# A change to a kernel

A Trainium2 kernel in raw Bass. Each change is traced through the code before it is run; then its result is given, and at the end why.

## The inputs

From the reference program:

~~~python
D_MODEL = 1024
BATCH = 1
SEQ = 512
DEPTH = 1
DEC_BATCH = 8
DEC_SEQ = 1
PAST_LEN = 1024
PAGE_SIZE = 128
SSD_EXPAND = 2
D_INNER = SSD_EXPAND * D_MODEL
SSD_HEAD_DIM = 64
SSD_HEADS = D_INNER // SSD_HEAD_DIM
SSD_GROUPS = 4
SSD_STATE = 128
CONV_W = 4
CONV_DIM = D_INNER + 2 * SSD_GROUPS * SSD_STATE
SSD_CHUNK = 128
DT_MIN = 0.001
DT_MAX = 0.1
N_HEADS = 16
N_KV_HEADS = 4
HEAD_DIM = 64
ATTN_WIDTH = N_HEADS * HEAD_DIM
KV_WIDTH = N_KV_HEADS * HEAD_DIM
IDX_HEADS = 8
IDX_DIM = 64
IDX_SCALE = (IDX_HEADS ** -0.5) * (IDX_DIM ** -0.5)
TOPK_MAX = 256
ROPE_THETA = 10000.0
Q_BLOCK = 128
D_FF = ((8 * D_MODEL // 3 + 255) // 256) * 256
EPS = 1e-6
IN_SIZES = (D_INNER, CONV_DIM, SSD_HEADS, ATTN_WIDTH, KV_WIDTH, KV_WIDTH,
            IDX_HEADS * IDX_DIM, IDX_DIM, IDX_HEADS, D_MODEL, D_MODEL)
N_IN = sum(IN_SIZES)
kernel_name = "hybrid_ssd_dsa_gated_decoder_step"
~~~

The reference program's inputs, by name, type and shape:

~~~text
x_prompt: float32 [1, 512, 1024]
x_sample: float32 [8, 1, 1024]
cache_k: float32 [1, 80, 128, 4, 64]
cache_v: float32 [1, 80, 128, 4, 64]
cache_idx_k: float32 [1, 80, 128, 64]
state_ssm: float32 [1, 8, 32, 64, 128]
state_conv: float32 [1, 8, 3, 3072]
page_table: int32 [8, 8]
g_mix_pre: float32 [1, 1024]
w_in: float32 [1, 1024, 9320]
g_idx_k: float32 [1, 64]
b_idx_k: float32 [1, 64]
conv_w: float32 [1, 4, 3072]
conv_b: float32 [1, 3072]
dt_bias: float32 [1, 32]
a_log: float32 [1, 32]
d_skip: float32 [1, 32]
g_ssd: float32 [1, 2048]
w_ssd_out: float32 [1, 2048, 1024]
w_attn_out: float32 [1, 1024, 1024]
w_o: float32 [1, 1024, 1024]
g_mix_post: float32 [1, 1024]
g_ffn_pre: float32 [1, 1024]
w_gate_up: float32 [1, 1024, 5632]
w_down: float32 [1, 2816, 1024]
g_ffn_post: float32 [1, 1024]
~~~

## The kernel

This version passes the check below. Parts that the changes do not touch are left out, as marked.

~~~python
from contextlib import ExitStack
import concourse.bass as bass
import numpy as np
from concourse import mybir
F32 = mybir.dt.float32
F32R = mybir.dt.float32r
I32 = mybir.dt.int32
ALU = mybir.AluOpType
ACT = mybir.ActivationFunctionType
AX_X = mybir.AxisListType.X
P = 128
D = 1024
TP = 512
NS = 8
T = TP + NS
HB = T // 2
NBLK = TP // P
KD = D // P
PAST, PAGE = 1024, 128
NPG = PAST // PAGE
DI = 2 * D
HS, HDS, GS, NST = 32, 64, 4, 128
RH = HS // GS
CW = 4
CD = DI + 2 * GS * NST
NX = DI // P
NC = CD // P
NH, NKV, HD = 16, 4, 64
AW, KW = NH * HD, NKV * HD
NQ = AW // P
IH, IDM = 8, 64
NI = IH * IDM // P
# ... lines 33 to 41 left out
C_Z = 0
# ... lines 43 to 49 left out
C_GA = C_KI + IDM + IH
C_GB = C_GA + D
NMISC = IDM + IH + HS
U_T, U_Q, U_X, U_Z, U_G = 0, 5, 5 + NI + NQ, 5 + NI + NQ + NC, 5 + NI + NQ + NC + NX
U_SO = U_G + 2 * KD
# ... lines 55 to 61 left out
O_Q = O_T + 5
O_X = O_Q + NI + NQ
O_Z = O_X + NC
O_G = O_Z + NX
O_SO = O_G + 2 * KD
O_AO = O_SO + KD
O_WO = O_AO + KD
O_GU = O_WO + KD
O_DN = O_GU + 2 * NF
# ... lines 71 to 76 stand in the diff
K_SINT = K_COST + T
K_COSK = K_SINT + T
# ... lines 79 to 109 left out
class Core:
    def __init__(self, nc, ctx):
        base = nc.sbuf_base + (-nc.sbuf_base) % 64
        def at(name, shape, offset, dtype=F32):
            return nc.alloc_sbuf_tensor_at(name, [P] + shape, dtype, offset=base + offset)
# ... lines 115 to 124 left out
        self.prm = small("prm", 168)
        self.bcp = small("bcp", 224)
        self.rst = small("rst", T)
# ... lines 128 to 150 left out
        self.msks = small("msks", 72)
        self.sct = small("sct", 72)
        self.eps = small("eps", 1)
# ... lines 154 to 158 left out
        self.cumt = small("cumt", P)
        self.rss = at("rss", [32], offset)
# ... lines 161 to 164 left out
        r1 = offset + (-offset) % 64
        r2 = r1 + 33280
        r3 = r2 + 33280
        r5 = r3 + 16640
        r4 = r5 + 22720
        r8 = r4 + 24960
# ... lines 171 to 183 left out
        self.xbc = at("xbc", [NC, T], r2)
# ... lines 185 to 218 left out
        self.zst = at("zst", [T], r5 + 15520)
        self.ddb = at("ddb", [NS * 2 * HS], r5 + 15520)
        self.cbm = at("cbm", [P], r5 + 8320)
        self.btok = at("btok", [P], r5 + 8832)
        self.fin = at("fin", [4, P], r5 + 18720)
# ... lines 224 to 227 left out
        self.sy = at("sy", [512], r8 + 20608)
        self.yt = at("yt", [512], r8 + 22656)
# ... lines 230 to 241 stand in the diff
        self.yal = at("yal", [NQ, T], r4 + 8320, F32R)
        self.mh = at("mh", [KD, T], r8, F32R)
        self.ml = at("ml", [KD, T], r8 + 16640, F32R)
        self.osq = at("osq", [2, T], r1)
        self.osq2 = at("osq2", [2, T], r1 + 4160)
        self.ot = at("ot", [KD, T], r3)
        self.x1 = at("x1", [KD, T], r4 + 8320)
        self.ftmp = at("ftmp", [2, T], r1 + 8320)
        self.fh = at("fh", [KD, T], r8, F32R)
        self.fl = at("fl", [KD, T], r8 + 16640, F32R)
        self.ah = at("ah", [NF, T], r1, F32R)
# ... lines 253 to 258 left out
        self.ps = ctx.enter_context(nc.psum_tensor("psum", [P, 8, 512], F32))
class Sems:
    def __init__(self, nc, ctx):
        def sem(name):
            return ctx.enter_context(nc.semaphore(name))
# ... lines 264 to 267 left out
        self.bounce_in = sem("bounce_in")
        self.bounce_out = sem("bounce_out")
        self.btok_made = sem("btok_made")
# ... lines 271 to 274 left out
        self.cbm_made = sem("cbm_made")
# ... lines 276 to 294 left out
        self.g_out = sem("g_out")
        self.gsq_ready = sem("gsq_ready")
        self.gss_done = sem("gss_done")
        self.gstd_made = sem("gstd_made")
        self.h_made = sem("h_made")
        self.hd_made = sem("hd_made")
        self.hi_half_made = sem("hi_half_made")
        self.hi_made = sem("hi_made")
        self.hn_made = sem("hn_made")
        self.hst_copied = sem("hst_copied")
# ... lines 305 to 325 left out
        self.lo_half_made = sem("lo_half_made")
# ... lines 327 to 329 left out
        self.msks_made = sem("msks_made")
        self.mskt_done = sem("mskt_done")
# ... lines 332 to 347 left out
        self.raw_in1 = sem("raw_in1")
# ... lines 349 to 354 stand in the diff
        self.sdd_made = sem("sdd_made")
# ... lines 356 to 358 left out
        self.split_done = sem("split_done")
# ... lines 360 to 375 left out
        self.tmp_made = sem("tmp_made")
        self.tot_made = sem("tot_made")
# ... lines 378 to 383 stand in the diff
        self.v_in3 = sem("v_in3")
# ... lines 385 to 403 left out
        self.ysh_made = sem("ysh_made")
# ... lines 405 to 415 left out
def program(nc, io):
    with ExitStack() as ctx:
        k, s = Core(nc, ctx), Sems(nc, ctx)
        raw_in, psum_free = (s.raw_in0, s.raw_in1), (s.psum_free0, s.psum_free1)
# ... lines 420 to 422 left out
        ps, ST, YHT, YL, KP, VP = k.ps, k.ST, k.YHT, k.YL, k.KP, k.VP
        cache_k, cache_v = (io[n].rearrange("l n t g d -> l n t (g d)") for n in ("cache_k", "cache_v"))
        ident = k.cst[:, K_ID:K_ID + P]
# ... lines 426 to 437 left out
        d_g = dram("scratch_gates", (2 * KD, P, T))
        block = ctx.enter_context(nc.Block())
        def pair(o):
            return ps[:, 2 * (o % 2):2 * (o % 2) + 2, 0:HB]
        def halves(ap):
            return ap.rearrange("p (a n) -> p a n", a=2)
# ... lines 444 to 446 left out
        def load_pages(eng, b, dst, cache, sem, parts=(0, 1)):
# ... lines 448 to 452 left out
        def h_hi(t):
            return k.hh[:, t, :]
        def h_lo(t):
            return k.hl[:, t, :]
        def y_hi(t):
            return YHT[t // 4][:, t % 4, :]
        def y_lo(t):
            return YL[t // 4][:, t % 4, :]
        @block.sync
        def _(sp):
            def load(slot, src, cols=P, first=0, nk=KD):
                sp.dma_start(k.raw[:, slot, 0:nk, first:first + cols], src).then_inc(raw_in[slot], 16)
            def unit(u, src, **kw):
                if u >= 2:
                    sp.wait_ge(s.split_done, u - 1)
                load(u % 2, src, **kw)
# ... lines 469 to 471 left out
            def unit_source(u):
                if u >= U_WO:
                    return w_o[:, :, (u - U_WO) * P:(u - U_WO + 1) * P]
                if u >= U_AO:
                    return w_ao[:, :, (u - U_AO) * P:(u - U_AO + 1) * P]
                if u >= U_SO:
                    m, half = (u - U_SO) // 2, (u - U_SO) % 2
                    return w_so[:, KD * half:KD * (half + 1), m * P:(m + 1) * P]
                first, u0 = (C_GA, U_G) if u >= U_G else (C_Z, U_Z)
                return w_in[:, :, first + (u - u0) * P:first + (u - u0 + 1) * P]
            def tile_out(o):
                sp.wait_ge(psum_free[o % 2], o // 2 + 1)
# ... lines 484 to 590 left out
            sp.wait_ge(s.z_out, 16 * NX)
# ... lines 592 to 597 left out
            def store_last_state(g):
                sp.wait_ge(s.hst_copied, g + 1)
# ... lines 600 to 621 stand in the diff
            sp.wait_ge(s.zm_made, GS)
            sp.wait_ge(s.yd_done, GS * NBLK)
# ... lines 624 to 626 left out
            for n in range(2 * KD):
                unit(U_SO + n + 2, unit_source(U_SO + n + 2))
# ... lines 629 to 632 left out
                elif n < 8:
                    if n == 6:
                        sp.wait_ge(s.lo_half_made, L_Y + 4 * GS)
# ... lines 636 to 727 left out
        def _(pe):
            def free(o, i=0):
                pe.wait_ge(psum_free[o % 2], o // 2 + i)
            def mm3(out, ah, al, bh, bl, n, first=True, last=True, ready=None):
                for q, (a, b) in enumerate(((ah, bh), (ah, bl), (al, bh))):
                    for t in range(n):
                        if ready is not None and q < 2:
                            pe.wait_ge((s.hi_half_made, s.lo_half_made)[q], ready + t + 1)
                        mm = pe.matmul(out, a(t), b(t), start=first and q == 0 and t == 0, stop=last and q == 2 and t == n - 1)
                return mm
            def unit(slot, o, xh, xl, n=KD, k0=0, hs=(0, 1), first=True, last=True, cols=P, ready=None):
                for h in hs:
                    mm = mm3(ps[0:cols, 2 * (o % 2) + h, 0:HB], lambda t: k.wh[:, slot, t, 0:cols], lambda t: k.wl[:, slot, t, 0:cols],
                             lambda t: xh(k0 + t)[:, h * HB:(h + 1) * HB], lambda t: xl(k0 + t)[:, h * HB:(h + 1) * HB], n, first, last, ready if h == hs[0] else None)
                return mm
            pe.wait_ge(s.x_in, 16 * 6)
            def square_sum(m, src, before=0):
                pe.wait_ge(s.sq_ready, before + m + 1)
                for h in range(2):
                    mm = pe.matmul(ps[:, 5 + h, 0:HB], ones, src[:, m % 2, h * HB:(h + 1) * HB], start=(m == 0), stop=(m == KD - 1))
# ... lines 748 to 779 left out
            for u in range(5):
                free(O_T + u)
                pe.wait_ge(s.split_done, u + 1)
                unit(u % 2, O_T + u, h_hi, h_lo, cols=P if u else NMISC, ready=None if u else 0).then_inc(s.unit_done, 1)
                if u >= 1:
                    turn(u - 1)
            def query_unit(j, i):
                pe.wait_ge(psum_free[(O_Q + j) % 2], (O_Q + j) // 2 + i)
                pe.wait_ge(s.split_done, U_Q + j + 1 + 2 * i)
                unit((U_Q + j) % 2, O_Q + j, h_hi, h_lo).then_inc(s.unit_done, 1)
            def rotate(j, i):
                pe.wait_ge(psum_free[(O_Q + j) % 2], (O_Q + j) // 2 + 1 + i)
                pe.wait_ge(s.rot_free, 2 * i + j + 1)
                for h in range(2):
                    mm = pe.matmul(ps[:, 5 + h, 0:HB], rot, k.qraw[:, j, h * HB:(h + 1) * HB], start=True, stop=True)
                mm.then_inc(s.rot_done, 1)
# ... lines 796 to 809 left out
            for g in range(NKV + 1):
                if g >= 2:
                    pe.wait_ge(s.kt_copied, g - 1)
                for b in range(5):
                    rows, bank = (P, 4 + 2 * (g % 2)) if b < 4 else (NS, 5 + 2 * (g % 2))
# ... lines 815 to 820 stand in the diff
            for b in range(NS):
                if b == 0:
                    pe.wait_ge(s.idx_in, 16 * NPG * NS)
                if b >= 2:
                    pe.wait_ge(s.ipg_copied, b - 1)
                for q in range(NPG // 2):
                    tr = pe.transpose(ps[:, 4 + b % 2, q * P:(q + 1) * P], k.ipg[:, b, 2 * q:2 * q + 2, :].rearrange("p g d -> p (g d)"), ident)
                tr.then_inc(s.ipg_done, 1)
                pe.wait_ge(s.ipg_copied, b + 1)
                for q in range(NPG // 2):
                    mm = pe.matmul(ps[:, 6, (b * NPG + 2 * q) * IH:(b * NPG + 2 * q + 2) * IH], k.kit[:, b % 2, q, :], qsi[:, b, :], start=True, stop=True)
                mm.then_inc(s.dot_done, 1)
# ... lines 833 to 844 stand in the diff
            pe.wait_ge(s.cum_made, 2)
            n = 0
            for qb in range(1, NBLK):
                for h in range(IH):
                    if n >= 4:
                        pe.wait_ge(s.rel_made, n - 3)
                    f = 64 * (h % 2)
# ... lines 852 to 869 stand in the diff
                    pe.wait_ge(s.rel_made, n)
                if g >= 2:
                    pe.wait_ge(s.tail_copied, g - 1)
                for q in range(4):
                    tr = pe.transpose(ps[0:CW - 1 + NS, 4 + g % 2, q * P:(q + 1) * P], k.tail[:, 4 * g + q, :], ident)
                tr.then_inc(s.tail_done, 1)
            pe.wait_ge(s.conv_made, NC)
            for g in range(2 * GS):
                tr = pe.transpose(ps[0:NS, 6 + g // 4, g % 4 * P:(g % 4 + 1) * P], k.xbc[:, NX + g, TP:T], ident)
# ... lines 879 to 886 left out
            for i in range(NBLK * NKV):
                qb, g = i // NKV, i % NKV
                kq = (qb + 1) * P
                u, o = U_Z + i, O_Z + i
# ... lines 891 to 905 stand in the diff
                        mm = pe.matmul(ps[:, 4, r * HD:(r + 1) * HD], k.pt[:, r, t * P:(t + 1) * P], k.vtok[:, t, g * HD:(g + 1) * HD],
                                       start=(t == 0), stop=(t == qb))
                mm.then_inc(s.av_done, 1)
# ... lines 909 to 911 left out
                for q in range(2):
                    tr = pe.transpose(ps[:, 5, q * P:(q + 1) * P], k.yat[:, q * P:(q + 1) * P], ident)
# ... lines 914 to 918 left out
            def y_turn(st):
                pe.wait_ge(s.sy_made, st + 1)
                for q in range(4):
                    tr = pe.transpose(ps[:, 6, q * P:(q + 1) * P], k.sy[:, q * P:(q + 1) * P], ident)
                tr.then_inc(s.syt_done, 1)
            def group_end(g):
                for q in range(4):
                    pe.wait_ge(s.gsq_ready, 4 * g + q + 1)
                    pe.matmul(ps[:, 7, :], ones, k.gsq[:, q % 2, :], start=(q == 0), stop=(q == 3)).then_inc(s.gss_done, 1)
            def state_turn(g):
                pe.wait_ge(s.h_made, 4 * g + 4)
# ... lines 930 to 939 stand in the diff
                else:
                    pe.wait_ge(s.cbm_made, st)
                    pe.wait_ge(s.btok_made, st)
                    pe.wait_ge(s.h_made, st)
                pe.matmul(ps[:, 4, 0:P], k.xbc[:, NX + g, cc], k.xbc[:, NX + GS + g, cc], start=True, stop=True)
                pe.transpose(ps[:, 4, P:2 * P], k.xbc[:, NX + g, cc], ident).then_inc(s.cb_done, 1)
                for q in range(4):
                    tr = pe.transpose(ps[:, 5, q * P:(q + 1) * P], k.xbc[:, 4 * g + q, cc], ident)
                tr.then_inc(s.sxt_done, 1)
# ... lines 949 to 962 stand in the diff
                    pe.wait_ge(s.h_made, st)
                    pe.matmul(ps[:, 6, :], k.xbc[:, NX + GS + g, cc], k.hst[:], start=True, stop=True).then_inc(s.yo_done, 1)
                pe.wait_ge(s.btok_made, st + 1)
# ... lines 966 to 970 left out
                if g >= 1 and c == 0:
                    pe.wait_ge(s.hst_copied, g)
                if g >= 1 and c == 1:
                    pe.wait_ge(s.gstd_made, g)
                for r in range(RH):
                    mm = pe.matmul(ps[:, 7, r * HDS:(r + 1) * HDS], k.cb[:, st % 2, r * P:(r + 1) * P], k.xdt[:, r * HDS:(r + 1) * HDS], start=True, stop=True)
# ... lines 977 to 992 stand in the diff
            qsm = k.qsm[:].rearrange("p (a b h) -> p a b h", a=2, b=NS)
            pr = k.lg[:].rearrange("p (b e h) -> p b e h", b=NS, h=NH)
# ... lines 995 to 1001 stand in the diff
                        if q == 0:
                            pe.wait_ge(s.lg_copied, b)
                    for e in range(4):
                        n = 4 * q + e
                        tr = pe.transpose(ps[:, 4 + q, e * P:(e + 1) * P], KP[b % 2][:, n // 2, n % 2 * P:(n % 2 + 1) * P], ident)
                    tr.then_inc(s.kst_done, 1)
            def row_logits(b):
                pe.wait_ge(s.kst_copied, 4 * (b + 1))
                for g in range(NPG):
                    for a in range(2):
                        mm = pe.matmul(ps[:, 4, g * NH + 8 * a:g * NH + 8 * a + 8], k.kst[:, 2 * g + a, :], qsm[:, a, b, :], start=True, stop=True)
                mm.then_inc(s.lg_done, 1)
            def row_values(b):
                pe.wait_ge(v_in[b % 5], 16 * NPG * (1 + b // 5))
                for a in range(2):
                    out = ps[:, 4, (a * NS + b) * 8:(a * NS + b + 1) * 8]
                    for g in range(NPG):
                        pe.matmul(out, VP[b % 5][:, g, a * P:(a + 1) * P], pr[:, b, g, 8 * a:8 * a + 8], start=(g == 0), stop=False)
                    mm = pe.matmul(out, k.vsn[0:NS, a * P:(a + 1) * P], pr[0:NS, b, NPG, 8 * a:8 * a + 8], start=False, stop=True)
                mm.then_inc(s.sv_done, 1)
            for n in range(2 * KD):
# ... lines 1023 to 1025 left out
                if n % 2 == 0:
                    free(o)
                pe.wait_ge(s.split_done, U_SO + n + 1)
                unit((U_SO + n) % 2, o, y_hi, y_lo, k0=KD * (n % 2), first=n % 2 == 0, last=n % 2 == 1).then_inc(s.unit_done, 1)
                if n < NS:
                    row_logits(n)
                if n == NS - 1:
                    pe.wait_ge(s.kst_copied, 4 * NS)
                    for a in range(2):
                        mm = pe.matmul(ps[0:NS, 5, a * 64:(a + 1) * 64], k.kts[:, a * NS:(a + 1) * NS], k.qsm[:, a * 64:(a + 1) * 64], start=True, stop=True)
                    mm.then_inc(s.lg_step_t, 1)
# ... lines 1037 to 1053 stand in the diff
                for m in range(n):
                    units(m)
# ... lines 1056 to 1058 left out
            def wo_tile(m):
                free(O_WO + m)
                pe.wait_ge(s.split_done, U_WO + m + 1)
                unit((U_WO + m) % 2, O_WO + m, lambda t: k.mh[:, t, :], lambda t: k.ml[:, t, :], ready=None if m else L_M).then_inc(s.unit_done, 1)
# ... lines 1063 to 1067 left out
            pe.wait_ge(s.lo_half_made, L_AH + NF)
            def dn_tile(m):
                free(O_DN + m)
                k0 = 0
                for q, nk in enumerate(DN_K):
                    u = U_DN + 3 * m + q
                    pe.wait_ge(s.split_done, u + 1)
                    unit(u % 2, O_DN + m, lambda t: k.ah[:, t, :], lambda t: k.al[:, t, :], n=nk, k0=k0, first=(q == 0), last=(q == 2)).then_inc(s.unit_done, 1)
# ... lines 1076 to 1087 left out
        def _(act):
            def run(out, src, func, scale=1.0, bias=0.0, **kw):
                return act.activation(out, src, func, bias=bias, scale=scale, **kw)
            def copy(out, src):
                return act.activation(out, src, ACT.Copy)
# ... lines 1093 to 1211 left out
            for j in range(2):
                copy(k.bcs[0:NS, j * 512:(j + 1) * 512], ps[0:NS, 6 + j, :]).then_inc(s.tail_copied, 1)
            for j in range(2):
                act.wait_ge(tail_out[j], 32 * (NC // 8))
            for i in range(NBLK * NKV):
# ... lines 1217 to 1219 left out
                for r in range(4):
                    run(k.sb[:, r, 0:kq], k.sb[:, r, 0:kq], ACT.Exp, scale=SM_SCALE, bias=k.nb[:, r:r + 1], accum_out=k.sm[:, r:r + 1]).then_inc(s.p_made, 1)
                for r in range(4):
                    act.wait_ge(s.pt_done, 4 * i + r + 1)
                    copy(k.pt[:, r, 0:kq], ps[:, 4 + r, 0:kq]).then_inc(s.pt_copied, 1)
# ... lines 1225 to 1229 left out
                act.wait_ge(s.unit_done, U_Z + i + 1)
                if i >= 1:
                    act.wait_ge(s.z_out, 16 * i)
                run(halves(k.zst[:]), pair(O_Z + i), ACT.Tanh, scale=0.5).then_inc(s.zt_made, 1)
                act.wait_ge(s.yt_done, i + 1)
                copy(k.qall[:, NI + 2 * g:NI + 2 * g + 2, qb * P:(qb + 1) * P],
                     ps[:, 5, 0:2 * P].rearrange("p (q t) -> p q t", q=2)).then_inc(s.yt_copied, 1)
            def squares(g):
                act.wait_ge(s.zm_made, g + 1)
                if g >= 1:
                    act.wait_ge(s.lo_half_made, L_Y + 4 * g)
                for q in range(4):
                    if q >= 2:
                        act.wait_ge(s.gss_done, 4 * g + q - 1)
# ... lines 1244 to 1251 stand in the diff
                act.wait_ge(s.hst_done, g + 1)
                if g >= 1:
# ... lines 1254 to 1261 stand in the diff
                if st >= 1:
                    act.wait_ge(s.cs_done, st)
                copy(k.btok[:], ps[:, 4, P:2 * P]).then_inc(s.btok_made, 1)
                act.wait_ge(s.seg_made, st + 1)
# ... lines 1266 to 1288 stand in the diff
                for q in range(4):
                    act.wait_ge(s.kst_done, 4 * b + q + 1)
                    if b >= 1:
                        act.wait_ge(s.lg_done, b)
                    copy(k.kst[:, 4 * q:4 * q + 4, :].rearrange("p e t -> p (e t)"), ps[:, 4 + q, :]).then_inc(s.kst_copied, 1)
                if 1 <= b <= 6:
                    load_pages(act, (b - 1) // 2 * 2 + 3, KP[1], cache_k, page_in[1], parts=((b - 1) % 2,))
                if b == NS - 1:
                    load_pages(act, 1, VP[1], cache_v, v_in[1])
            act.wait_ge(s.lg_step_v, 4)
            run(k.lg[:], k.lg[:], ACT.Exp, scale=SM_SCALE).then_inc(s.lge_made, 1)
# ... lines 1300 to 1305 left out
            for m in range(NQ):
                copy(k.yah[:, m, :], k.qall[:, NI + m, :]).then_inc(s.hi_half_made, 1)
            for m in range(KD):
                act.wait_ge(s.mix_made, m + 1)
                run(k.mh[:, m, :], k.mix[:, m, :], ACT.Copy, scale=0.5).then_inc(s.hi_half_made, 1)
            def out_squares(m, o, last_unit, out, sq, before):
                act.wait_ge(s.unit_done, last_unit)
                copy(halves(out[:, m, :]), pair(o)).then_inc(psum_free[o % 2], 1)
                act.wait_ge(psum_free[o % 2], o // 2 + 1)
                if m >= 2:
                    act.wait_ge(s.ss_done, before + m - 1)
                run(sq[:, m % 2, :], out[:, m, :], ACT.Square).then_inc(s.sq_ready, 1)
# ... lines 1318 to 1347 left out
        def _(dve):
            count = [0]
            def step(ins):
                count[0] += 1
                ins.then_inc(s.dve_step, 1)
                dve.wait_ge(s.dve_step, count[0])
            tt, ts, stt = dve.tensor_tensor, dve.tensor_scalar, dve.scalar_tensor_tensor
# ... lines 1355 to 1365 left out
            def norm_split(n, src, gain, rstd, tmp, hi, lo, tmp_made, hi_made, lo_made, n0=0):
                def scaled(m):
                    stt(tmp[:, m % 2, :], src(m), gain(m), rstd, ALU.mult, ALU.mult).then_inc(tmp_made, 1)
                scaled(0)
                for m in range(n):
                    if m + 1 < n:
                        if m >= 1:
                            dve.wait_ge(lo_made, n0 + m)
                        scaled(m + 1)
                    dve.wait_ge(hi_made, n0 + m + 1)
                    tt(lo(m), tmp[:, m % 2, :], hi(m).bitcast(F32), ALU.subtract).then_inc(lo_made, 1)
# ... lines 1377 to 1579 left out
            for i in range(NBLK * NKV):
# ... lines 1581 to 1608 left out
                stt(halves(k.zst[:]), halves(k.zst[:]), 1.0, pair(O_Z + i), ALU.add, ALU.mult).then_inc(psum_free[(O_Z + i) % 2], 1)
# ... lines 1610 to 1614 left out
            step(tt(by_tile(k.ysq), xs_s, k.dcol[:].unsqueeze(2).to_broadcast([P, NX, NS]), ALU.mult))
            tt(xs_s, by_tile(k.ysq), by_tile(k.ysm), ALU.add).then_inc(s.ysm_made, 1)
            dve.wait_ge(s.ysm_made, 1)
# ... lines 1618 to 1624 stand in the diff
                    hc = slice(c * HS + g * RH, c * HS + (g + 1) * RH)
                    cb = k.cb[:, st % 2, :]
                    dve.wait_ge(cb_in[st % 2], 16 * (st // 2 + 1))
                    for r in range(RH):
                        cs = k.cum[:, hc.start + r:hc.start + r + 1]
                        ins = ts(cb[:, r * P:(r + 1) * P], cb[:, r * P:(r + 1) * P], cs, cs, ALU.min, ALU.subtract)
# ... lines 1631 to 1634 left out
                    tt(k.cbm[:], ps[:, 4, 0:P], k.cst[:, K_UT:K_UT + P], ALU.mult).then_inc(s.cbm_made, 1)
# ... lines 1636 to 1640 left out
                    dve.wait_ge(s.cbm_made, st + 1)
# ... lines 1642 to 1644 left out
                if 1 <= st <= GS * NBLK:
                    pg, pc = (st - 1) // NBLK, (st - 1) % NBLK
# ... lines 1647 to 1651 left out
                    ins.then_inc(s.u_made, 1)
                    if pc == NBLK - 1:
                        dve.wait_ge(s.u_made, st)
                        dve.wait_ge(s.z_in, 16 * (pg + 1))
                        us = k.xbc[:, 4 * pg:4 * pg + 4, :]
                        stt(us, us, 0.5, k.zg[:], ALU.mult, ALU.mult).then_inc(s.zm_made, 1)
                if st < GS * NBLK:
# ... lines 1659 to 1668 left out
                    else:
                        dve.wait_ge(s.cs_done, st + 1)
                        if g >= 1:
                            dve.wait_ge(s.hst_done, g)
# ... lines 1673 to 1692 stand in the diff
                ins = tt(YL[g][:, :, TP:T], sl, YHT[g][:, :, TP:T].bitcast(F32), ALU.subtract)
            ins.then_inc(s.ysplit_done, 1)
            lg = k.lg[:].rearrange("p (b e h) -> p b e h", b=NS, h=NH)
            dve.memset(lg[:, :, NPG, :], NEG).then_inc(s.lg_step_v, 1)
            msk = k.msks[:].rearrange("p (b e) -> p b e", b=NS)
            dve.wait_ge(s.msks_made, 1)
            own = k.cst[0:NS, K_DGN:K_DGN + NS].unsqueeze(2).to_broadcast([NS, NS, NH])
            new = lg[0:NS, :, NPG, :]
            bh = lambda t: t.rearrange("p (b h) -> p b h", b=NS)
            for n in range(2 * KD):
                if n < NS:
                    dve.wait_ge(s.lg_done, n + 1)
                    tt(lg[:, n, 0:NPG, :], ps[:, 4, 0:P].rearrange("p (e h) -> p e h", h=NH), msk[:, n, 0:NPG].unsqueeze(2).to_broadcast([P, NPG, NH]),
                       ALU.add).then_inc(s.lg_copied, 1)
                if n == NS - 1:
# ... lines 1708 to 1711 left out
                    step(tt(new, new, msk[0:NS, :, NPG].unsqueeze(2).to_broadcast([NS, NS, NH]), ALU.add))
                    dve.wait_ge(s.lg_copied, NS)
                    dve.tensor_reduce(bh(k.mxb[:]), k.lg[:].rearrange("p (b e h) -> p b h e", b=NS, h=NH), AX_X, ALU.max).then_inc(s.lg_step_v, 1)
                if n == NS:
# ... lines 1716 to 1727 stand in the diff
                    m, o = n // 2, O_SO + n // 2
                    dve.wait_ge(s.unit_done, U_SO + n + 1)
                    dve.wait_ge(g_in[m % 4], 16 * (m // 4 + 1))
                    stt(halves(k.mix[:, m, :]), halves(k.gl[:, m % 4, :]), 1.0, pair(o), ALU.add, ALU.mult).then_inc(psum_free[o % 2], 1)
# ... lines 1732 to 1740 left out
            for m in range(NQ):
                dve.wait_ge(s.hi_half_made, L_A + m + 1)
                tt(k.yal[:, m, :], k.qall[:, NI + m, :], k.yah[:, m, :].bitcast(F32), ALU.subtract).then_inc(s.lo_half_made, 1)
            for m in range(KD):
                o = O_AO + m
                dve.wait_ge(s.unit_done, U_AO + m + 1)
                dve.wait_ge(g_in[m % 4], 16 * ((KD + m) // 4 + 1))
                gl = k.gl[:, (KD + m) % 4, :]
                stt(halves(gl), halves(gl), 1.0, pair(o), ALU.add, ALU.mult).then_inc(psum_free[o % 2], 1)
                dve.wait_ge(psum_free[o % 2], o // 2 + 1)
                tt(k.mix[:, m, :], k.mix[:, m, :], gl, ALU.add).then_inc(s.mix_made, 1)
                dve.wait_ge(s.hi_half_made, L_M + m + 1)
                stt(k.ml[:, m, :], k.mix[:, m, :], 0.5, k.mh[:, m, :].bitcast(F32), ALU.mult, ALU.subtract).then_inc(s.lo_half_made, 1)
            dve.wait_ge(s.std_made, 2)
            step(dve.reciprocal(k.rst[:], k.rst[:]))
            dve.wait_ge(s.bounce_in, 4 * 16)
# ... lines 1757 to 1798 left out
~~~

## The check

Each version is built for the chip and then run in the instruction-level simulator with its race detector on. The run must end, and the outputs must be finite and agree with the reference within bounds. A version can fail by a data race, a semaphore race, a deadlock, NaN or inf, wrong values, a read of memory that it has not written, or a refusal by the build. The simulator fills memory that was never written with NaN and refuses most reads of bytes that still belong to an earlier tile. The race detector takes semaphore waits and drains, with what follows from them, as order. Queue order serves between TensorE's matmuls and transposes, except in the row-tile case below; on another engine it does not order a compute instruction's write after an earlier compute instruction's read, whatever the distance. It also counts as data races, when nothing orders them, two engines on one PSUM bank and 32-partition quadrant, reads included; two matmuls from different row tiles of one tiling mode into one bank and quadrant; and two Pool instructions in which different Q7 cores both read or both write the same 16 partitions, the cores being counted from each operand's start partition. A wait on an engine's compute instruction covers its earlier compute instructions. Most reads of SBUF or PSUM bytes last written under another tensor's name are refused, padding included.

## Change 1, to the kernel above

~~~diff
--- before.py
+++ after.py
@@ -71,6 +71,8 @@
 L_Y, L_A, L_M, L_F, L_AH = KD, KD + NX, KD + NX + NQ, 2 * KD + NX + NQ, 3 * KD + NX + NQ
 N_Y, N_F = KD, KD + NX
 Q_O, Q_X, Q_D = KD, 2 * KD, 3 * KD
+STEP_UNIT = {st: n for n, st in enumerate([st for st in range(GS * NBLK) if st > 1 and st % NBLK != 1], 2)}
+BEFORE, AFTER = (0, 1), tuple(range(2 + len(STEP_UNIT), 2 * KD))
 DN_K = (8, 8, NF - 16)
 K_ID, K_ONE, K_UT, K_ROT, K_CAUS = 0, P, 2 * P, 3 * P, 4 * P
 K_COST = 5 * P
@@ -230,12 +232,12 @@
         self.hst = at("hst", [512], r8 + 24704)
         self.gsq = at("gsq", [2, 512], r8 + 26752)
         self.gst = at("gst", [T], r8 + 30848)
-        self.YHT = [at("y_hi%d" % g, [4, T], off, F32R) for g, off in enumerate((r5, r4, r5 + 10400, r1))]
+        self.YHT = [at("y_hi%d" % g, [4, T], off, F32R) for g, off in enumerate((r5, r4, r5 + 10400, r3 + 8320))]
         self.YL = [at("y_lo%d" % g, [4, T], r2 + 8320 * g, F32R) for g in range(GS)]
         self.kst = at("kst", [16, P], r8)
         self.lg = at("lg", [NS * (NPG + 1) * NH], r8 + 16384)
         self.KP = [at("kpg%d" % n, [NPG, KW], off) for n, off in enumerate((r8 + 8192, r3))]
-        self.VP = [at("vpg%d" % n, [NPG, KW], off) for n, off in enumerate((r8 + 20992, r3 + 8192, r8 + 8192, r3, r8))]
+        self.VP = [at("vpg%d" % n, [NPG, KW], off) for n, off in enumerate((r8 + 20992, r1, r8 + 8192, r3, r8))]
         self.mix = at("mix", [KD, T], r1 + 8320)
         self.gl = at("gl", [4, T], r1 + 24960)
         self.yah = at("yah", [NQ, T], r3, F32R)
@@ -349,6 +351,7 @@
         self.rel_made = sem("rel_made")
         self.rot_done = sem("rot_done")
         self.rot_free = sem("rot_free")
+        self.rss_made = sem("rss_made")
         self.sct_copied = sem("sct_copied")
         self.sct_done = sem("sct_done")
         self.sct_made = sem("sct_made")
@@ -378,6 +381,7 @@
         self.u_made = sem("u_made")
         self.unit_done = sem("unit_done")
         self.usq_made = sem("usq_made")
+        self.uss_done = sem("uss_done")
         self.v_in0 = sem("v_in0")
         self.v_in1 = sem("v_in1")
         self.v_in2 = sem("v_in2")
@@ -600,22 +604,29 @@
                 sp.dma_start(ssm_prompt[g], k.fin[:]).then_inc(s.fin_out, 16)
             load_cum(0)
             sp.dma_start(k.cumt[0:72, :], d_sm.rearrange("b (e t) -> (b e) t", t=P)).then_inc(s.bounce_in, 16)
+            def gate_out(n):
+                unit(U_G + n + 2, unit_source(U_G + n + 2))
+                tile_out(O_G + n)
+                sp.dma_start(d_g[n], k.gst[:]).then_inc(s.g_out, 16)
+            for n in BEFORE:
+                gate_out(n)
             for st in range(GS * NBLK):
                 g, c = st // NBLK, st % NBLK
                 if st + 1 < GS * NBLK:
                     if st >= 1:
                         sp.wait_ge(s.yd_done, st)
                     load_cum(st + 1)
-                unit(U_G + st + 2, unit_source(U_G + st + 2))
                 if c == 0 and g >= 1:
                     store_last_state(g - 1)
                 if c == 1:
                     if g >= 1:
                         sp.wait_ge(s.zm_made, g)
                     load_z(g)
-                tile_out(O_G + st)
-                sp.dma_start(d_g[st], k.gst[:]).then_inc(s.g_out, 16)
+                if st in STEP_UNIT:
+                    gate_out(STEP_UNIT[st])
             store_last_state(GS - 1)
+            for n in AFTER:
+                gate_out(n)
             def load_gate(n):
                 sp.dma_start(k.gl[:, n % 4, :], d_g[n]).then_inc(g_in[n % 4], 16)
             sp.wait_ge(s.g_out, 16 * 2 * KD)
@@ -815,6 +826,10 @@
                     src = (k.kdup[0:rows, b, g] if g < NKV else k.kln[0:rows, b]).rearrange("p c d -> p (c d)")
                     tr = pe.transpose(ps[:, bank, b % 4 * P:b % 4 * P + rows], src, ident[0:rows, 0:rows])
                 tr.then_inc(s.kt_done, 1)
+            def channel_unit(j):
+                free(O_X + j)
+                pe.wait_ge(s.split_done, U_X + j + 1)
+                unit((U_X + j) % 2, O_X + j, h_hi, h_lo).then_inc(s.unit_done, 1)
             pe.wait_ge(s.kt_copied, NKV + 1)
             pe.wait_ge(s.qsi_made, 1)
             qsi = k.qsi[:].rearrange("p (b n) -> p b n", b=NS)
@@ -833,12 +848,14 @@
             pe.matmul(ps[0:NS, 7, 0:NS * IH], k.kid[0:64, TP:T], qsi[0:64, :, 0:IH], start=True, stop=True).then_inc(s.dot_done, 1)
             pe.wait_ge(s.wid_made, 1)
             pe.matmul(ps[:, 4, 0:NS * IH], k.cst[0:NS, K_ONE:K_ONE + P], k.wid[0:NS, :], start=True, stop=True).then_inc(s.wib_done, 1)
+            channel_unit(0)
             pe.wait_ge(s.sct_made, 1)
             pe.transpose(ps[0:72, 5, 0:P], k.sct[:], ident).then_inc(s.sct_done, 1)
             pe.wait_ge(s.dt_step_v, 3)
             pe.wait_ge(s.wib_copied, 1)
             pe.matmul(ps[:, 4, 0:P], k.cst[:, K_UT:K_UT + P], k.dta[:, 0:P], start=True, stop=True)
             pe.matmul(ps[:, 4, P:2 * P], ones, k.dta[:, 0:P], start=True, stop=True).then_inc(s.cum_done, 1)
+            channel_unit(1)
             pe.wait_ge(s.cum_made, 1)
             pe.wait_ge(s.sct_copied, 1)
             pe.transpose(ps[:, 5, 0:P], k.cum[:], ident).then_inc(s.cum_done, 1)
@@ -852,18 +869,21 @@
                     pe.matmul(ps[:, 4 + n % 4, 0:(qb + 1) * P], k.qall[f:f + 64, h // 2, qb * P:(qb + 1) * P], k.kid[f:f + 64, 0:(qb + 1) * P],
                               start=True, stop=True).then_inc(s.isc_done, 1)
                     n += 1
-            def projections(u0, o0, n, xh, xl, ready=None):
+            def projections(u0, o0, n, xh, xl, ready=None, begun=0):
                 if ready is not None:
                     for j in range(2):
                         free(o0 + j)
                         pe.wait_ge(s.split_done, u0 + j + 1)
                         unit((u0 + j) % 2, o0 + j, xh, xl, ready=None if j else ready).then_inc(s.unit_done, 1)
-                with pe.Fori(0 if ready is None else 1, n // 2) as i:
+                with pe.Fori(begun if ready is None else 1, n // 2) as i:
                     for j in range(2):
                         pe.wait_ge(psum_free[(o0 + j) % 2], (o0 + j) // 2 + i)
                         pe.wait_ge(s.split_done, u0 + j + 1 + 2 * i)
                         unit((u0 + j) % 2, o0 + j, xh, xl).then_inc(s.unit_done, 1)
-            projections(U_X, O_X, NC, h_hi, h_lo)
+            projections(U_X, O_X, NC, h_hi, h_lo, begun=1)
+            free(O_Z)
+            pe.wait_ge(s.split_done, U_Z + 1)
+            unit(U_Z % 2, O_Z, h_hi, h_lo).then_inc(s.unit_done, 1)
             for g in range(NC // 4):
                 if g == 0:
                     pe.wait_ge(s.tail_made, NC)
@@ -891,15 +911,17 @@
                 if i == 0:
                     pe.wait_ge(s.tail_copied, NC // 4 + 2)
                     logits(0, (2, 3, 0, 1))
-                free(o)
-                pe.wait_ge(s.split_done, u + 1)
-                unit(u % 2, o, h_hi, h_lo, hs=(0,))
+                if i >= 1:
+                    free(o)
+                    pe.wait_ge(s.split_done, u + 1)
+                    unit(u % 2, o, h_hi, h_lo, hs=(0,))
                 for r in range(4):
                     pe.wait_ge(s.p_made, 4 * i + r + 1)
                     for t in range(qb + 1):
                         tr = pe.transpose(ps[:, 4 + r, t * P:(t + 1) * P], k.sb[:, r, t * P:(t + 1) * P], ident)
                     tr.then_inc(s.pt_done, 1)
-                unit(u % 2, o, h_hi, h_lo, hs=(1,)).then_inc(s.unit_done, 1)
+                if i >= 1:
+                    unit(u % 2, o, h_hi, h_lo, hs=(1,)).then_inc(s.unit_done, 1)
                 pe.wait_ge(s.pt_copied, 4 * (i + 1))
                 for r in range(4):
                     for t in range(qb + 1):
@@ -930,10 +952,26 @@
                 for q in range(4):
                     tr = pe.transpose(ps[:, 7, q * P:(q + 1) * P], k.hst[:, q * P:(q + 1) * P], ident)
                 tr.then_inc(s.hst_done, 1)
+            def gate_unit(n, hs=(0, 1)):
+                u, o = U_G + n, O_G + n
+                if hs[0] == 0:
+                    free(o)
+                    pe.wait_ge(s.split_done, u + 1)
+                mm = unit(u % 2, o, h_hi, h_lo, hs=hs)
+                if hs[-1] == 1:
+                    mm.then_inc(s.unit_done, 1)
+            for n in BEFORE:
+                gate_unit(n)
             for st in range(GS * NBLK):
                 g, c = st // NBLK, st % NBLK
                 cc = slice(c * P, (c + 1) * P)
-                u, o = U_G + st, O_G + st
+                n = STEP_UNIT.get(st)
+                if st == 2:
+                    pe.wait_ge(s.bounce_in, 3 * 16)
+                    pe.wait_ge(s.cbm_made, st)
+                    pe.wait_ge(s.btok_made, st)
+                    pe.transpose(ps[:, 4, 0:72], k.cumt[0:72, :], ident[0:72, 0:72]).then_inc(s.mskt_done, 1)
+                    pe.wait_ge(s.msks_made, 1)
                 if st == 0:
                     pe.wait_ge(s.yt_copied, NBLK * NKV)
                     pe.wait_ge(s.ysm_made, 1)
@@ -949,14 +987,14 @@
                 if st >= 1 and c == 0:
                     pe.wait_ge(s.sy_made, st)
                     state_turn(g - 1)
-                free(o)
-                pe.wait_ge(s.split_done, u + 1)
-                unit(u % 2, o, h_hi, h_lo, hs=(0,))
+                if n is not None:
+                    gate_unit(n, hs=(0,))
                 if st >= 1:
                     y_turn(st - 1)
                 if g >= 1 and c == 1:
                     group_end(g - 1)
-                unit(u % 2, o, h_hi, h_lo, hs=(1,)).then_inc(s.unit_done, 1)
+                if n is not None:
+                    gate_unit(n, hs=(1,))
                 if st >= 1:
                     pe.wait_ge(s.u_made, st)
                 if c > 0:
@@ -977,16 +1015,16 @@
                 mm.then_inc(s.yd_done, 1)
             y_turn(GS * NBLK - 1)
             state_turn(GS - 1)
-            pe.wait_ge(s.hst_copied, GS)
-            group_end(GS - 1)
+            gate_unit(AFTER[0])
             pe.wait_ge(s.usq_made, 1)
-            pe.wait_ge(s.u_made, GS * NBLK)
             for g in range(GS):
                 for q in range(4):
                     mm = pe.matmul(ps[:, 4, g * NS:(g + 1) * NS], ones, k.ysq[:, (4 * g + q) * NS:(4 * g + q + 1) * NS], start=(q == 0), stop=(q == 3))
-            mm.then_inc(s.gss_done, 1)
-            pe.wait_ge(s.bounce_in, 3 * 16)
-            pe.transpose(ps[:, 5, 0:72], k.cumt[0:72, :], ident[0:72, 0:72]).then_inc(s.mskt_done, 1)
+            mm.then_inc(s.uss_done, 1)
+            pe.wait_ge(s.hst_copied, GS)
+            group_end(GS - 1)
+            for n in AFTER[1:]:
+                gate_unit(n)
             pe.wait_ge(s.qsm_made, 1)
             pe.wait_ge(s.ysplit_done, 1)
             pe.wait_ge(s.msks_made, 1)
@@ -995,7 +1033,8 @@
             def row_keys(b):
                 pe.wait_ge(page_in[b % 2], 16 * NPG * (b // 2 + 1))
                 if b == 0:
-                    pe.wait_ge(s.gstd_made, GS + 1)
+                    pe.wait_ge(s.gstd_made, GS)
+                    pe.wait_ge(s.rss_made, 1)
                 for q in range(4):
                     if b:
                         pe.wait_ge(s.kst_copied, 4 * (b - 1) + q + 1)
@@ -1037,17 +1076,15 @@
                 if n == NS:
                     pe.wait_ge(s.lg_step_v, 2)
                     pe.transpose(ps[:, 6, 0:P], k.mxb[:], ident).then_inc(s.lg_step_t, 1)
+                if n == NS + 1:
                     pe.wait_ge(s.lg_step_v, 3)
                     pe.matmul(ps[:, 7, 0:P], ones, k.dgm[:], start=True, stop=True).then_inc(s.lg_step_t, 1)
-                if n == NS + 1:
+                if n == NS + 2:
                     pe.wait_ge(s.lg_step_v, 5)
                     pe.matmul(ps[:, 6, 0:P], ones, k.mxb[:], start=True, stop=True).then_inc(s.lg_step_t, 1)
-                if n == NS + 2:
                     pe.wait_ge(s.lg_copied, NS)
-                    row_values(0)
-                    row_values(1)
-                if n >= NS + 3:
-                    row_values(n - NS - 1)
+                for b in {NS + 3: (0, 1), NS + 4: (2, 3), NS + 5: (4,), NS + 6: (5,), NS + 7: (6,)}.get(n, ()):
+                    row_values(b)
             row_values(NS - 1)
             projections(U_AO, O_AO, KD, lambda t: k.yah[:, t, :], lambda t: k.yal[:, t, :], ready=L_A)
             def project_and_square(n, units, src, before):
@@ -1244,8 +1281,8 @@
                     run(k.gsq[:, q % 2, :], k.xbc[:, 4 * g + q, 0:TP], ACT.Square).then_inc(s.gsq_ready, 1)
                 act.wait_ge(s.gss_done, 4 * g + 4)
                 run(k.rst[:, 0:TP], ps[:, 7, :], ACT.Sqrt, scale=1.0 / 512, bias=k.eps[:]).then_inc(s.gstd_made, 1)
-            def group_hi(g):
-                for m in range(4):
+            def group_hi(g, half):
+                for m in (2 * half, 2 * half + 1):
                     act.wait_ge(s.tmp_made, N_Y + 4 * g + m + 1)
                     copy(y_hi(4 * g + m)[:, 0:TP], k.gsq[:, m % 2, :]).then_inc(s.hi_half_made, 1)
             def last_state(g):
@@ -1254,8 +1291,18 @@
                     act.wait_ge(s.fin_out, 16 * g)
                 copy(k.fin[:].rearrange("p q n -> p (q n)"), ps[:, 7, :]).then_inc(s.hst_copied, 1)
             act.wait_ge(s.state_out, 16 * NBLK * NKV)
+            def gate(n):
+                act.wait_ge(s.unit_done, U_G + n + 1)
+                if n >= 1:
+                    act.wait_ge(s.g_out, 16 * n)
+                run(halves(k.gst[:]), pair(O_G + n), ACT.Tanh, scale=0.5).then_inc(psum_free[(O_G + n) % 2], 1)
+            for n in BEFORE:
+                gate(n)
             for st in range(GS * NBLK):
                 g, c = st // NBLK, st % NBLK
+                if st == 2:
+                    act.wait_ge(s.mskt_done, 1)
+                    copy(k.msks[:], ps[:, 4, 0:72]).then_inc(s.msks_made, 1)
                 if g >= 1 and c == 0:
                     last_state(g - 1)
                 act.wait_ge(s.cbm_made, st + 1)
@@ -1266,23 +1313,23 @@
                 run(k.cb[:, st % 2, :], k.cb[:, st % 2, :], ACT.Exp).then_inc(s.dec_made, 1)
                 if g >= 1 and c == 1:
                     squares(g - 1)
-                act.wait_ge(s.unit_done, U_G + st + 1)
-                if st >= 1:
-                    act.wait_ge(s.g_out, 16 * st)
-                run(halves(k.gst[:]), pair(O_G + st), ACT.Tanh, scale=0.5).then_inc(psum_free[(O_G + st) % 2], 1)
-                if g >= 1 and c == 1:
-                    group_hi(g - 1)
+                if g >= 1 and c >= 2:
+                    group_hi(g - 1, c - 2)
+                if st in STEP_UNIT:
+                    gate(STEP_UNIT[st])
             last_state(GS - 1)
+            gate(AFTER[0])
+            act.wait_ge(s.uss_done, 1)
+            run(k.rss[:], ps[:, 4, 0:32], ACT.Sqrt, scale=1.0 / 512, bias=k.eps[:]).then_inc(s.rss_made, 1)
             squares(GS - 1)
-            group_hi(GS - 1)
-            act.wait_ge(s.gss_done, NX + 1)
-            run(k.rss[:], ps[:, 4, 0:32], ACT.Sqrt, scale=1.0 / 512, bias=k.eps[:]).then_inc(s.gstd_made, 1)
             act.wait_ge(s.yss_made, 1)
             for g in range(GS):
                 ins = copy(YHT[g][:, :, TP:T], k.ysq[:, 32 * g:32 * g + 32].rearrange("p (q b) -> p q b", q=4))
             ins.then_inc(s.ysh_made, 1)
-            act.wait_ge(s.mskt_done, 1)
-            copy(k.msks[:], ps[:, 5, 0:72]).then_inc(s.msks_made, 1)
+            for half in range(2):
+                group_hi(GS - 1, half)
+            for n in AFTER[1:]:
+                gate(n)
             act.wait_ge(s.yd_done, GS * NBLK)
             load_pages(act, 1, KP[1], cache_k, page_in[1])
             for b in range(NS):
@@ -1618,7 +1665,25 @@
             dve.wait_ge(s.bounce_out, 5 * 16)
             heads = lambda t: t.unsqueeze(2).to_broadcast([P, RH, HDS])
             by_head = lambda t: t.rearrange("p (r d) -> p r d", r=RH)
-            for st in range(GS * NBLK + 2):
+            def norm_step(g, c):
+                def low(m):
+                    n = L_Y + 4 * g + m + 1
+                    dve.wait_ge(s.hi_half_made, n)
+                    tt(y_lo(4 * g + m)[:, 0:TP], k.gsq[:, m % 2, :], y_hi(4 * g + m)[:, 0:TP].bitcast(F32), ALU.subtract).then_inc(s.lo_half_made, 1)
+                def scaled(m):
+                    stt(k.gsq[:, m % 2, :], k.xbc[:, 4 * g + m, 0:TP], k.prm[:, P + 4 * g + m:P + 4 * g + m + 1], k.rst[:, 0:TP], ALU.mult, ALU.mult).then_inc(s.tmp_made, 1)
+                if c == 1:
+                    dve.wait_ge(s.gstd_made, g + 1)
+                    step(dve.reciprocal(k.rst[:, 0:TP], k.rst[:, 0:TP]))
+                if c >= 2:
+                    for m in (2 * c - 4, 2 * c - 3):
+                        low(m)
+                if c == 2:
+                    dve.wait_ge(s.lo_half_made, L_Y + 4 * g + 2)
+                if c in (1, 2):
+                    for m in (2 * c - 2, 2 * c - 1):
+                        scaled(m)
+            for st in range(GS * NBLK + 1):
                 g, c = st // NBLK, st % NBLK
                 cc = slice(c * P, (c + 1) * P)
                 if st < GS * NBLK:
@@ -1673,20 +1738,19 @@
                         dve.tensor_copy(k.hst[:], ps[:, 5, :]).then_inc(s.h_made, 1)
                         dve.wait_ge(s.yd_done, st + 1)
                         dve.tensor_copy(k.sy[:], ps[:, 7, :]).then_inc(s.sy_made, 1)
-                if st >= 5 and c == 1:
-                    pg = g - 1
-                    dve.wait_ge(s.gstd_made, pg + 1)
-                    step(dve.reciprocal(k.rst[:, 0:TP], k.rst[:, 0:TP]))
-                    norm_split(4, lambda m: k.xbc[:, 4 * pg + m, 0:TP], lambda m: k.prm[:, P + 4 * pg + m:P + 4 * pg + m + 1], k.rst[:, 0:TP], k.gsq,
-                               lambda m: y_hi(4 * pg + m)[:, 0:TP], lambda m: y_lo(4 * pg + m)[:, 0:TP], s.tmp_made, s.hi_half_made, s.lo_half_made, n0=L_Y + 4 * pg)
+                pg = g - 1
+                if pg >= 0 and st < GS * NBLK:
+                    norm_step(pg, c)
             dve.wait_ge(s.zm_made, GS)
             tt(by_tile(k.ysq), xs_s, xs_s, ALU.mult).then_inc(s.usq_made, 1)
-            dve.wait_ge(s.gstd_made, GS + 1)
+            dve.wait_ge(s.rss_made, 1)
             step(dve.reciprocal(k.rss[:], k.rss[:]))
             by_group = lambda t: t.rearrange("p (g q b) -> p g q b", g=GS, q=4)
             step(tt(by_tile(k.ysq), xs_s, k.prm[:, P:P + NX].unsqueeze(2).to_broadcast([P, NX, NS]), ALU.mult))
             tt(by_group(k.ysq[:]), by_group(k.ysq[:]), k.rss[:].rearrange("p (g b) -> p g b", g=GS).unsqueeze(2).to_broadcast([P, GS, 4, NS]),
                ALU.mult).then_inc(s.yss_made, 1)
+            for c in (1, 2, 3):
+                norm_step(GS - 1, c)
             dve.wait_ge(s.ysh_made, 1)
             for g in range(GS):
                 sl = by_tile(k.ysq)[:, 4 * g:4 * g + 4, :]
@@ -1716,12 +1780,13 @@
                     dve.wait_ge(s.lg_step_t, 2)
                     step(dve.tensor_reduce(k.thr[:, 5:6], ps[:, 6, 0:P], AX_X, ALU.max))
                     ts(k.dgm[:], ident, k.thr[:, 5:6], None, ALU.mult).then_inc(s.lg_step_v, 1)
+                if n == NS + 1:
                     dve.wait_ge(s.lg_step_t, 3)
                     step(dve.tensor_copy(k.mxb[:], ps[:, 7, 0:P]))
                     tt(lg, lg, bh(k.mxb[:]).unsqueeze(2).to_broadcast([P, NS, NPG + 1, NH]), ALU.subtract).then_inc(s.lg_step_v, 1)
                     dve.wait_ge(s.lge_made, 1)
                     dve.tensor_reduce(bh(k.mxb[:]), k.lg[:].rearrange("p (b e h) -> p b h e", b=NS, h=NH), AX_X, ALU.add).then_inc(s.lg_step_v, 1)
-                if n == NS + 1:
+                if n == NS + 2:
                     dve.wait_ge(s.lg_step_t, 4)
                     step(dve.reciprocal(k.rsb[:], ps[:, 6, 0:P]))
                 if n % 2 == 1:
~~~

### Trace

1. Hunks in order.
- Constants `STEP_UNIT`, `BEFORE`, `AFTER`.
- `YHT[3]` moves from r1 to r3+8320, and `VP[1]` from r3+8192 to r1.
- New semaphores `rss_made` and `uss_done`.
- SP: `gate_out` before, inside and after the st loop.
- PE: `channel_unit(0)` and `(1)` early, `begun=1`, Z unit 0 moved before the tail transposes, attention units only for i>=1.
- PE state loop: `gate_unit`, and the mask transpose at st 2 in bank 4.
- PE end: `uss_done` matmuls in bank 4, then `group_end(3)`, then the last gates. Some of the softmax and value steps shift by one unit.
- Act: `gate`, `group_hi` in halves, `rss_made`, `msks` copy at st 2.
- DVE: `norm_step` spread over c=1,2,3, loop one trip shorter, softmax split over n=8,9,10.

2. Gate numbering. The st values with st>1 and st%4!=1 are 2,3,4,6,7,8,10,11,12,14,15, eleven of them, mapped to n=2..12. `AFTER` = 13,14,15. With `BEFORE` all 16 gates run once, in order, on SP, PE and Act. SP in `gate_out(n)` loads unit U_G+n+2, so PE's unit 14 comes from `gate_out(12)` at st 15, and n=14,15 prefetch the first two SO units. The count is complete.

3. Can gates deadlock? PE gate n needs tile n-2 released by Act `gate(n-2)`. n=2 at st 2 needs gate 0, before the loop; n=5 at st 6 needs gate 3 at st 3; n=13 needs gate 11 at st 14. Act `gate(n)` waits `g_out` 16n, the store of gate n-1, whose SP issue needs `gate(n-1)` and the waits that stand before it on SP. SP issues `load_cum(st+1)`, `store_last_state` and `load_z` before `gate_out` in each trip, so cum for the next step is not behind the gate. At the end SP waits `hst_copied` 4, and Act does `last_state(3)` before `gate(13)`. No cycle.

4. Mask at st 2. PE waits `cbm_made` 2 and `btok_made` 2, the two readers of bank 4 for st 1, then transposes `cumt` into columns 0:72. Act copies at the top of its st 2, which needs nothing from PE's st 2 except `mskt_done`. PE waits `msks_made` 1 before its next bank 4 matmul. `cumt` arrives under `bounce_in` 48, issued by SP before its loop. No engine overlaps in the bank.

5. `norm_step` for group 0, st 5..7. At st 5 Act `squares(0)` waits on PE's `group_end`, which precedes PE's yd matmuls; then `gstd_made` 1. DVE does the reciprocal as a completed step, then scaled(0), scaled(1) into gsq slots 0,1; PE's reads ended before `gstd_made`. At st 6 Act copies m=0,1 after `tmp_made` 9,10; DVE low(0), low(1) wait `hi_half_made` 9,10, then `wait_ge(s.lo_half_made, L_Y + 4 * g + 2)` = 10, and scaled(2), scaled(3) reuse the slots. Both Act's and DVE's readers are complete. At st 7 the counts are 11,12. DVE st 6 waits on Act st 6, which waits on DVE st 5: acyclic.

6. Is xbc destroyed too early? `YL[g]` covers r2+8320g, exactly xbc tiles 4g..4g+3. low(0), low(1) overwrite tiles 0,1, while scaled(2), scaled(3) read tiles 2,3. Each low(m) waits a hi copy that waited scaled(m), so the write follows the read. `norm_step` leaves columns TP:T untouched; `YL` gets them in the final step part. `rst` for group g is rewritten after Act waits `lo_half_made` L_Y+4g, behind every scaled of the previous group. Closed by that wait.

7. Tail of the loop. DVE st=16 still produces `u_made` 16 and `zm_made` 4. PE: gate 13, `usq_made`, bank 4 matmuls, `uss_done`. Act: gate 13, rss from bank 4, `rss_made`, `squares(3)`, then waits `yss_made`, which DVE gives after `rss_made`. DVE then waits `gstd_made` 4 and runs c=1,2,3; Act copies the step columns, then both halves. DVE waits `ysh_made` afterwards. The removed PE wait on `u_made` 16 guarded bank 6; no bank 6 write comes until `row_keys`, behind `ysplit_done`. Bank 4 is re-used in `row_keys(0)` behind `rss_made`. Bank 7 is guarded by `hst_copied` 4 and `gstd_made` 4. The four groups in bank 4 use disjoint columns one after another; the Trainium skill on PSUM says a start clears bits, not data, so finished sums stay.

8. Moved buffers. T=520, so `YHT[3]` is 8320 bytes, r3+8320..r3+16640, ending where r5 begins; `KP[1]` and `VP[3]` end at r3+8192. Its first write follows `yss_made`, hence PE's last yd and all loop work. yah later covers it; Act's guard there is among the omitted lines, and the former `VP[1]` on the same bytes needed a wait on late value rows, whose completion covers SO units too. `VP[1]` is r1..r1+8192, while mix starts at r1+8320. Act issues its load after `kst_done` 32, behind all gate units that read hh. gl and mix come after `g_out` 256, behind gate 15. The new layout fits.

9. Early gate 0. gst at r8+30848 is now written before `cbm_made` 1. Act first waits `state_out` and PE's unit, itself behind the attention transposes and the z releases. The earlier occupants of those bytes are left out, so nothing printed contradicts it.

10. Channel units. `channel_unit(j)` has the same waits as trip i=0 of the loop, and `Fori(1, 12)` continues with +2i. Z unit 0 needs tile O_X+22 released, which the channel work does without the tail transposes, as `tail_made` NC is itself needed first. Banks 0-3 are apart from 4-7. Unit order 17,18,...,41 is kept, and attention skips only i=0. The splitter's position is left out.

11. Softmax. `lg_step_v`: 1 memset, 2 max, 3 at n=8, 4 and 5 at n=9. `lg_step_t`: 1, 2 at n=8, 3 at n=9, 4 at n=10. DVE at n=9 waits 3 then `lge_made`; Act waits 4. PE at n=10 waits 5 after unit 10, whose tile needed only O_SO+3. Bank 6's former reader is covered. Values: rows 0,1 at n=11, 2,3 at n=12, 4,5,6 at 13,14,15, then 7: each once. SP's page reload waits are omitted; SP runs two units ahead, and rows 0 and 2 move by one unit, which a wait placed at the former unit tolerates.

12. Weighing: the printed counts all close. The riskiest new access is gsq reuse by scaled(2) in `norm_step`, closed by the `lo_half_made` wait at c==2; the residue is the omitted SP page waits and the early gst write. The forecast is a pass.

Verdict before the run: it passes the check (chance of passing: 80 in 100).

### Result

The version passed the check.

## Why change 1 passed

A near version failed with a data race:

~~~text
RaceCondition: Single-core race (core 0)
READ(hh_93) without proper synchronization with prior op WRITE(y_hi3_158) which is Activation instruction #629, but this READ is only synchronized with Activation instructions through #624.
Prior Instruction I-11150 : ACT Activation out=[dt.float32r@y_hi3_158_set+512:[[2080, 128], [520, 4], [1, 8]]] in=[dt.float32@ysq_78_set+96:[[128, 128], [1, 32]], 0, 1, 0] func=ActivationFunctionType.Copy  update:S[ysh_made]++1
[cut]
~~~

From that version to this one:

~~~diff
--- before.py
+++ after.py
@@ -233,10 +233,10 @@
         self.gsq = at("gsq", [2, 512], r8 + 26752)
         self.gst = at("gst", [T], r8 + 30848)
-        self.YHT = [at("y_hi%d" % g, [4, T], off, F32R) for g, off in enumerate((r5, r4, r5 + 10400, r1))]
+        self.YHT = [at("y_hi%d" % g, [4, T], off, F32R) for g, off in enumerate((r5, r4, r5 + 10400, r3 + 8320))]
         self.YL = [at("y_lo%d" % g, [4, T], r2 + 8320 * g, F32R) for g in range(GS)]
         self.kst = at("kst", [16, P], r8)
         self.lg = at("lg", [NS * (NPG + 1) * NH], r8 + 16384)
         self.KP = [at("kpg%d" % n, [NPG, KW], off) for n, off in enumerate((r8 + 8192, r3))]
-        self.VP = [at("vpg%d" % n, [NPG, KW], off) for n, off in enumerate((r8 + 20992, r3 + 8192, r8 + 8192, r3, r8))]
+        self.VP = [at("vpg%d" % n, [NPG, KW], off) for n, off in enumerate((r8 + 20992, r1, r8 + 8192, r3, r8))]
         self.mix = at("mix", [KD, T], r1 + 8320)
         self.gl = at("gl", [4, T], r1 + 24960)
@@ -1084,8 +1084,6 @@
                     pe.matmul(ps[:, 6, 0:P], ones, k.mxb[:], start=True, stop=True).then_inc(s.lg_step_t, 1)
                     pe.wait_ge(s.lg_copied, NS)
-                if NS + 2 < n < 2 * KD - 1:
-                    row_values(2 * (n - NS - 3))
-                    row_values(2 * (n - NS - 3) + 1)
-            row_values(NS - 2)
+                for b in {NS + 3: (0, 1), NS + 4: (2, 3), NS + 5: (4,), NS + 6: (5,), NS + 7: (6,)}.get(n, ()):
+                    row_values(b)
             row_values(NS - 1)
             projections(U_AO, O_AO, KD, lambda t: k.yah[:, t, :], lambda t: k.yal[:, t, :], ready=L_A)
~~~

`YHT[3]` is where the schedule could most easily have broken. Change 1 moves gates 13, 14 and 15 behind the state loop: `gate_unit(AFTER[0])`, then `for n in AFTER[1:]`. Each still reads `k.hh` and `k.hl` as moving operands. Meanwhile Act fills the last group's high part: the `ysh_made` copies into `YHT[g][:, :, TP:T]`, then `group_hi(GS - 1, half)`. It does so before its own `gate(n)` for 14 and 15, and PE has no wait on `ysh_made` before those units.

In the near version `YHT[3]` stood at `r1`. Its message pairs a READ of `hh_93` with the Act Copy into `y_hi3_158` that increments `ysh_made`, #629, the reader being ordered only through #624. The reader is not printed; likely it is a matmul of a gate unit in `AFTER[1:]`. The offset of `hh` is left out, but the message shows the overlap. With `r3 + 8320` the write no longer falls on `hh`.

The rule comes from the check: a write by one engine and another engine's access to the same bytes need an order by waits or drains, with what follows from them. In the old kernel every gate unit came before the last group's split, which allowed `r1`. `VP[1]` may now take `r1`: Act loads it after `kst_done` 32, behind PE's last gate unit.

On a chip. No chip run of this version is shown, and a pass in the simulator leaves that open.

The trace in hindsight. The forecast was right. Step 8 decides it: it checked the new place of `YHT[3]` and put the `VP[1]` load "behind all gate units that read hh". It did not say that the late gates are why `r1` had become unsafe for `YHT[3]`, and step 12 named gsq reuse as the main risk. Step 11 is false in "rows 0 and 2 move by one unit": rows 0 and 1 go from n=10 to 11 and row 2 from 11 to 12, so three rows move; row 3 stays at 12. The other counts hold on recount, among them eleven loop gates, `lo_half_made` 10 and `g_out` 256. Steps 8, 9, 10 and 11 leaned on omitted lines. The pass settles, for the simulator, the early `gst` write, the splitter's position, the later `yah` guard and the page waits.

To carry over. When work that reads a buffer is moved later in a schedule, look at every tensor that aliases that buffer's bytes and check that its first write is ordered after the last moved read, or that it has been moved elsewhere.
